# A change to a kernel

A Trainium2 kernel in Tile for eight cores. Each change is traced through the code before it is run; then its result is given, and at the end why.

## The inputs

From the reference program:

~~~python
D_MODEL = 1024
BATCH = 1
SEQ = 256
DEPTH = 1
D_MIX = D_MODEL
D_LRU = D_MIX // 2
N_LRU_BLOCKS = 8
LRU_BLOCK = D_LRU // N_LRU_BLOCKS
CONV_WIDTH = 4
RG_C = 8.0
N_HEADS = 8
HEAD_DIM = (D_MIX - D_LRU) // N_HEADS
D_ATTN = N_HEADS * HEAD_DIM
ROT_DIM = HEAD_DIM // 4
ROPE_THETA = 500000.0
MOBA_BLOCK = 256
MOBA_TOPK = 3
Q_CHUNK = 8
MEM_LEN = 256
N_XHEADS = 4
XHEAD_DIM = D_MODEL // N_XHEADS
N_GROUPS = 4
EXPERTS_PER_GROUP = 8
N_EXPERTS = N_GROUPS * EXPERTS_PER_GROUP
EXPERT_TOPK = 2
D_FF_EXPERT = D_MODEL // 2
MOE_ROWS = 128
D_IN = 2 * D_LRU + 3 * D_ATTN
EPS = 1e-6
kernel_name = 'hymba_rglru_moba_hmoe_block'
~~~

The reference program's inputs, by name, type and shape, before any split over the cores:

~~~text
x: bfloat16 [1, 256, 1024]
mem: bfloat16 [1, 256, 1024]
norm_mix: bfloat16 [1, 1024]
w_in: bfloat16 [1, 1024, 2560]
conv_w: bfloat16 [1, 4, 512]
conv_b: bfloat16 [1, 512]
w_rg: bfloat16 [1, 8, 64, 64]
b_rg: bfloat16 [1, 512]
w_ig: bfloat16 [1, 8, 64, 64]
b_ig: bfloat16 [1, 512]
lru_lambda: bfloat16 [1, 512]
norm_lru_out: bfloat16 [1, 512]
norm_attn_out: bfloat16 [1, 512]
w_out: bfloat16 [1, 1024, 1024]
norm_cross: bfloat16 [1, 1024]
norm_mem: bfloat16 [1, 1024]
w_xq: bfloat16 [1, 1024, 1024]
w_xkv: bfloat16 [1, 1024, 2048]
w_xo: bfloat16 [1, 1024, 1024]
norm_ffn: bfloat16 [1, 1024]
w_router_group: bfloat16 [1, 1024, 4]
b_router_group: bfloat16 [1, 4]
w_router_expert: bfloat16 [1, 1024, 32]
b_router_expert: bfloat16 [1, 32]
w_gate_up: bfloat16 [1, 32, 1024, 1024]
w_down: bfloat16 [1, 32, 512, 1024]
norm_final: bfloat16 [1024]
~~~

## The kernel

This version passes the check below.

~~~python
import numpy as np
import concourse.bass as bass
from concourse import mybir
from concourse.masks import make_identity
BF = mybir.dt.bfloat16
F16 = mybir.dt.float16
F32 = mybir.dt.float32
AF = mybir.ActivationFunctionType
OP = mybir.AluOpType
AX = mybir.AxisListType
EPS = 1e-6
ALL = ("core_a", "core_b", "hbm")
HEAD = ("core_a", "core_b")
CAP = 32
N0, N1, N2, N3 = 17, 8, 7, 7
def input_shard_spec():
    return {
        "conv_w": (None, None, ALL),
        "conv_b": (None, ALL),
        "w_rg": (None, ALL, None, None),
        "b_rg": (None, ALL),
        "w_ig": (None, ALL, None, None),
        "b_ig": (None, ALL),
        "lru_lambda": (None, ALL),
        "norm_lru_out": (None, ALL),
        "norm_attn_out": (None, ALL),
        "w_out": (None, None, ALL),
        "norm_cross": (None, ALL),
        "w_xq": (None, None, HEAD),
        "w_xo": (None, HEAD, None),
        "norm_ffn": (None, ALL),
        "w_router_group": (None, ALL, None),
        "w_router_expert": (None, ALL, None),
        "w_gate_up": (None, ALL, None, None),
        "w_down": (None, ALL, None, None),
        "norm_final": (ALL,),
    }
def _rope_tables():
    inv = 500000.0 ** (-np.arange(0, 16, 2, dtype=np.float32) / 16)
    ang = np.arange(256, dtype=np.float32)[:, None] * inv[None, :].astype(np.float32)
    c, s = np.cos(ang).T, np.sin(ang).T
    return np.concatenate([np.concatenate([c, c], 0), np.concatenate([-s, s], 0)], 1).astype(np.float32)
def kernel(tc, ins, outs):
    nc = tc.nc
    G8 = [list(range(8))]
    act, ts, tt, stt = nc.scalar.activation, nc.vector.tensor_scalar, nc.vector.tensor_tensor, nc.vector.scalar_tensor_tensor
    def dep(inst, on):
        tc.add_manual_dep(inst.ins, on.ins.name, mybir.DependencyInfo(mybir.DependencyClass.Sync, mybir.DependencyReason.DATA), reason="pace")
    def order(inst, on):
        tc.add_manual_dep(inst.ins, on.ins.name, mybir.DependencyInfo(mybir.DependencyClass.NoSync, mybir.DependencyReason.SCHED_ONLY), reason="order")
    ENG = {mybir.EngineType.PE, mybir.EngineType.Activation, mybir.EngineType.DVE, mybir.EngineType.SP}
    with tc.manual_schedule(engines=ENG), tc.tile_pool(name="sb", bufs=1) as sb, tc.tile_pool(name="psum", bufs=6, space=bass.MemoryType.PSUM) as pp, tc.tile_pool(name="psum2", bufs=2, space=bass.MemoryType.PSUM) as pp2:
        SHARE = {'R3': 't1', 'wk': 't1', 'wv': 't2', 'R5': 't2', 'xs': 't3', 'P6': 't3', 'xh': 't4', 'R6': 't4', 'P6b': 't8', 'R6b': 't1', 'xl': 't5', 'R2': 't5', 'mT': 't6', 'R7': 't6', 'mL': 't7', 'ot': 't7', 'W': 't8', 'P2': 't8', 'rope': 't9', 's1': 't9', 'rc': 't10', 'yb': 't10', 'junk2': 't10', 'junk3': 't9', 'dgx': 't20', 'dgm': 't20', 'Wsw': 't11', 'xsel': 't11', 'xp': 't12', 'hs': 't12', 'hb': 't13', 'r1': 't13', 'hT': 't14', 'r2': 't14', 'O': 't15', 'qT': 't15', 'kT': 't16', 'h2gT': 't16', 'wo': 't17', 'R4': 't17', 'ysq': 't18', 'h1gT': 't18'}
        def T(shape, dt, name):
            return sb.tile(shape, dt, name=name, tag=SHARE.get(name, name))
        def PS(dt=F32):
            return pp.tile([128, 512 if dt == F32 else 1024], dt, tag="ps", name="ps")
        def PK(dt=F32):
            return pp2.tile([128, 512 if dt == F32 else 1024], dt, tag="pk", name="pk")
        class InOrder:
            last = None
            def __getattr__(self, name):
                def call(*a, **k):
                    i = getattr(nc.gpsimd, name)(*a, **k)
                    if InOrder.last is not None:
                        order(i, InOrder.last)
                    InOrder.last = i
                    return i
                return call
        gp = InOrder()
        epst = T([128, 1], F32, "epst")
        nc.vector.memset(epst[:], EPS)
        act(epst2 := T([128, 1], F32, "epst2")[:], epst[:], AF.Square)
        pida = nc.scalar.partition_id()
        onesb = T([128, 512], BF, "onesb")
        nc.vector.memset(onesb[:], 1.0)
        pls = pld = gp.dma_start
        ptt, pts = gp.tensor_tensor, gp.tensor_scalar
        lam = T([64, 1], BF, "lam")
        pls(out=lam[:], in_=ins["lru_lambda"][0].rearrange("(c o) -> c o", o=1))
        def ident(t):
            gp.memset(t[:], 0.0)
            gp.affine_select(out=t[:], in_=t[:], compare_op=OP.not_equal, fill=1.0, base=0, pattern=[[-1, 128]], channel_multiplier=1)
        idb = T([128, 128], BF, "idb")
        ident(idb)
        prow = T([8, 128], BF, "prow")
        nc.vector.memset(prow[:], 0.0)
        gmr = T([128, 8], BF, "gmr")
        nc.sync.dma_start(out=gmr[:], in_=ins["norm_mix"][0].rearrange("(p k) -> p k", p=128))
        xs = T([128, 2, 1024], BF, "xs")
        xv = ins["x"][0].rearrange("(h p) d -> p h d", p=128)
        nc.sync.dma_start(out=xs[:, 0], in_=xv[:, 0])
        nc.sync.dma_start(out=xs[:, 1], in_=xv[:, 1])
        W = T([128, 8, 320], BF, "W")
        i_w = []
        wj = ins["w_in"][0].rearrange("(p k) (j c) -> p (k j) c", p=128, j=5)
        for k in (0, 2, 4, 6):
            i_w.append(nc.scalar.dma_start(out=W[:, k:k + 2].rearrange("p k (j c) -> p (k j) c", j=5), in_=wj[:, 5 * k:5 * k + 10, bass.ds(pida * 64, 64)]))
        wrib = T([64, 128], BF, "wrib")
        pls(out=wrib[:, 0:64], in_=ins["w_rg"][0, 0])
        pls(out=wrib[:, 64:128], in_=ins["w_ig"][0, 0])
        gmm = T([128, 8], BF, "gmm")
        pls(out=prow[6:7, 64:128], in_=ins["b_ig"][0:1, :])
        pls(out=prow[7:8, 0:64], in_=ins["norm_lru_out"][0:1, :])
        pls(out=prow[7:8, 64:128], in_=ins["norm_attn_out"][0:1, :])
        id32 = T([128, 128], F32, "id32")
        ident(id32)
        pld(out=gmm[:], in_=ins["norm_mem"][0].rearrange("(p k) -> p k", p=128))
        nhalf = T([128, 8], F32, "nhalf")
        gp.memset(nhalf[:], -0.5)
        rope = T([128, 512], F32, "rope")
        rt = nc.inline_tensor(_rope_tables(), name="ropetab")
        nc.sync.dma_start(out=prow[0:4, 0:64], in_=ins["conv_w"][0])
        nc.sync.dma_start(out=prow[4:5, 0:64], in_=ins["conv_b"][0:1, :])
        nc.sync.dma_start(out=prow[6:7, 0:64], in_=ins["b_rg"][0:1, :])
        nc.vector.memset(rope[:, 0:256], 1.0)
        nc.vector.memset(rope[:, 256:512], 0.0)
        nc.sync.dma_start(out=rope[0:16, :], in_=rt[:, :])
        nc.sync.dma_start(out=rope[64:80, :], in_=rt[:, :])
        prow2 = T([2, 128], BF, "prow2")
        wr = T([128, 36], BF, "wr")
        rb = T([128, 36], BF, "rb")
        gfrow = T([128, 128], BF, "gfrow")
        gzrow = T([128, 128], BF, "gzrow")
        pid = nc.sync.partition_id()
        mh = pid % 2
        ms = T([128, 2, 1024], BF, "ms")
        wk = T([128, 8, 256], BF, "wk")
        wv = T([128, 8, 256], BF, "wv")
        kvv = ins["w_xkv"][0].rearrange("(p k) c -> p k c", p=128)
        hd = (pid // 2) * 256
        wxo = T([128, 2, 1024], BF, "wxo")
        wo = T([128, 8, 128], BF, "wo")
        wov = ins["w_out"][0].rearrange("(h r p) c -> h p r c", h=2, p=64)
        wxq = T([128, 8, 256], BF, "wxq")
        wxqv = ins["w_xq"][0].rearrange("(k p) c -> p k c", p=128)
        wxov = ins["w_xo"][0].rearrange("(k p) c -> p k c", p=128)
        bulk = [(ms[:, 0], ins["mem"][0, bass.ds(mh * 128, 128), :]), (ms[:, 1], ins["mem"][0, bass.ds(128 - mh * 128, 128), :])]
        bulk += [(wk[:, k:k + 4], kvv[:, k:k + 4, bass.ds(hd, 256)]) for k in (0, 4)]
        bulk += [(wv[:, k:k + 4], kvv[:, k:k + 4, bass.ds(hd + 1024, 256)]) for k in (0, 4)]
        bulk += [(wo[0:64], wov[0]), (wo[64:128], wov[1])]
        bulk += [(wxo[:, k], wxov[:, k]) for k in range(2)]
        bulk += [(wxq[:, k:k + 4], wxqv[:, k:k + 4]) for k in (0, 4)]
        wgu = [T([128, 8, 1024], BF, f"wgu{e}") for e in range(4)]
        wdn = [T([128, 4, 1024], BF, f"wdn{e}") for e in range(4)]
        for half in range(2):
            for e in range(4):
                v = ins["w_gate_up"][0, e].rearrange("(k p) f -> p k f", p=128)
                for k2 in range(0, 8, 2):
                    bulk.append((wgu[e][:, k2:k2 + 2, 512 * half:512 * half + 512], v[:, k2:k2 + 2, 512 * half:512 * half + 512]))
        for n in range(2):
            for e in range(4):
                v = ins["w_down"][0, e].rearrange("(k p) f -> p k f", p=128)
                for k in (0, 2):
                    bulk.append((wdn[e][:, k:k + 2, 512 * n:512 * n + 512], v[:, k:k + 2, 512 * n:512 * n + 512]))
        prev = list(i_w)
        bulk = iter(bulk)
        def load(n, after=None):
            for j in range(n):
                x = next(bulk, None)
                if x is None:
                    return
                d = nc.sync.dma_start(out=x[0], in_=x[1])
                if after is not None and j == 0:
                    dep(d, after)
                dep(d, prev[-4])
                prev.append(d)
        load(N0)
        ones32 = T([128, 128], F32, "ones32")
        nc.vector.memset(ones32[:], 1.0)
        Wsw = T([128, 8, 128], BF, "Wsw")
        nc.vector.memset(Wsw[:], 0.0)
        xp = T([64, 259], F32, "xp")
        nc.vector.memset(xp[:, 0:3], 0.0)
        P1f = T([128, 264], F32, "P1")
        P1 = P1f[:].bitcast(BF)
        nc.vector.memset(P1f[:, 256:264], 0.0)
        pidv = nc.vector.partition_id()
        def rsqrt(out, ss, n, cols, tmp):
            gp.tensor_scalar(tmp, ss, 1.0 / n, EPS, OP.mult, OP.add)
            gp.tensor_tensor(out, tmp, nhalf[:, 0:cols], OP.pow)
        def warm(n, src, ncol=512):
            w = PK()
            for _ in range(n):
                nc.tensor.matmul(w[:, 0:ncol], onesb[:, 0:128], src, start=True, stop=True)
        warm(5, onesb[:])
        gmix32 = T([128, 8], F32, "gmix32")
        nc.vector.tensor_copy(gmix32[:], gmr[:])
        junk = T([128, 1024], BF, "junk")
        junk2 = T([128, 1024], BF, "junk2")
        ssx = T([128, 4], F32, "ssx")
        rsx = T([128, 2], F32, "rsx")
        e1 = T([64, 12], F32, "e1")
        xh = T([128, 8, 256], BF, "xh")
        xl = T([128, 8, 256], BF, "xl")
        dgx = T([128, 2, 128], F32, "dgx")
        act(junk[:], xs[:, 0], AF.Square, accum_out=ssx[:, 0:1])
        stt(junk2[:], xs[:, 1], 1.0, xs[:, 1], OP.mult, OP.mult, accum_out=ssx[:, 1:2])
        stt(e1[:, 8:9], lam[:], -1.0, lam[:], OP.mult, OP.min)
        def wswap(k):
            for b in (0, 64):
                gp.tensor_copy(Wsw[:, k, b:b + 8], W[:, k, 128 + b + 8:128 + b + 16])
                gp.tensor_copy(Wsw[:, k, b + 8:b + 16], W[:, k, 128 + b:128 + b + 8])
        rsqrt(rsx[:], ssx[:, 0:2], 1024, 2, ssx[:, 2:4])
        for h in range(2):
            pts(dgx[:, h], id32[:], rsx[:, h:h + 1], None, OP.mult)
        wswap(slice(0, 4))
        wswap(slice(4, 8))
        def split2(pt, k2, g32, hi, lo):
            for k in (k2, k2 + 1):
                act(hi[:, k], pt[:, 256 * (k - k2):256 * (k - k2) + 256], AF.Copy, scale=g32[:, k:k + 1])
            for k in (k2, k2 + 1):
                stt(lo[:, k], pt[:, 256 * (k - k2):256 * (k - k2) + 256], g32[:, k:k + 1], hi[:, k], OP.mult, OP.subtract)
        def tpose2(src, k2):
            pt = PS(BF)
            for k in range(2):
                for h in range(2):
                    nc.tensor.transpose(pt[:, 256 * k + 128 * h:256 * k + 128 * h + 128], src[:, h].rearrange("p (d k) -> p k d", k=8)[:, k2 + k], idb[:])
            return pt
        xpt = [PS(BF) for _ in range(4)]
        for h in range(2):
            for k in range(8):
                nc.tensor.transpose(xpt[k // 2][:, 256 * (k % 2) + 128 * h:256 * (k % 2) + 128 * h + 128], xs[:, h].rearrange("p (d k) -> p k d", k=8)[:, k], idb[:])
        for k in range(0, 8, 2):
            split2(xpt[k // 2], k, gmix32, xh, xl)
            if k == 2:
                act(e1[:, 1:2], e1[:, 8:9], AF.Exp)
        p_lru, p_qk, p_sw, p_v = PS(), PS(), PS(), PS()
        bcx, p_pr = PK(), PK(BF)
        def proj1(dst, wt, k):
            for i, a in enumerate((xh, xl)):
                nc.tensor.matmul(dst[:, 0:256], wt, a[:, k], start=(k == 0 and i == 0), stop=(k == 7 and i == 1))
        for k in range(8):
            proj1(p_lru, W[:, k, 0:128], k)
            if k % 2:
                proj1(p_qk, W[:, k // 2, 128:256], k // 2)
            if k == 5:
                nc.tensor.matmul(bcx[:, 0:256], ones32[:], dgx[:].rearrange("p h t -> p (h t)"), start=True, stop=True)
        nc.tensor.transpose(p_pr[:, 0:8], prow[:], idb[0:8, 0:8])
        for k in range(4, 8):
            proj1(p_qk, W[:, k, 128:256], k)
        for k in range(8):
            proj1(p_sw, Wsw[:, k], k)
        rbc = T([128, 256], F32, "rbc")
        act(rbc[:], bcx[:, 0:256], AF.Copy)
        rc = T([128, 512], F32, "rc")
        r1 = T([128, 256], F32, "r1")
        r2 = T([128, 256], F32, "r2")
        ptt(rc[:, 256:512], rope[:, 256:512], rbc[:], OP.mult)
        ptt(rc[:, 0:256], rope[:, 0:256], rbc[:], OP.mult)
        prm = T([128, 8], F32, "prm")
        nc.vector.tensor_copy(prm[:], p_pr[:, 0:8])
        cw32, cb32 = prm[0:64, 0:4], prm[0:64, 4:5]
        gy = prm[:, 7:8]
        bri = T([128, 1], F32, "bri")
        pts(bri[:], prm[:, 6:7], 0.5, None, OP.mult)
        wri = T([64, 128], F32, "wri")
        gp.tensor_copy(wri[:], wrib[:])
        mask = T([128, 3, 128], F32, "mask")
        gp.memset(mask[:], 0.0)
        for j in (0, 2):
            gp.affine_select(out=mask[:, j], in_=mask[:, j], pattern=[[-1, 128]], compare_op=OP.is_ge, fill=-1e30, base=0, channel_multiplier=1)
        tt(xp[:, 3:259], p_lru[0:64, 0:256], rbc[0:64], OP.mult)
        xc = T([64, 256], F32, "xc")
        act(xc[:], xp[:, 0:256], AF.Identity, bias=cb32, scale=cw32[:, 0:1])
        ts(e1[:, 2:3], e1[:, 1:2], 2.0, None, OP.add)
        nc.vector.reciprocal(e1[:, 2:3], e1[:, 2:3])
        tt(e1[:, 2:3], e1[:, 2:3], e1[:, 1:2], OP.mult)
        tt(e1[:, 3:4], e1[:, 2:3], e1[:, 2:3], OP.mult)
        ts(e1[:, 4:5], e1[:, 3:4], 2.0 / 3, 2.0, OP.mult, OP.add)
        tt(e1[:, 4:5], e1[:, 4:5], e1[:, 2:3], OP.mult)
        act(e1[:, 5:6], e1[:, 4:5], AF.Tanh, scale=0.5)
        ts(e1[:, 7:8], lam[:], -1.0, 0.0, OP.mult, OP.max)
        ts(e1[:, 3:4], e1[:, 3:4], -0.5, 0.5, OP.mult, OP.add)
        for j in range(1, 4):
            stt(xc[:], xp[:, j:j + 256], cw32[:, j:j + 1], xc[:], OP.mult, OP.add)
        nc.vector.reciprocal(e1[:, 3:4], e1[:, 3:4])
        tt(e1[:, 6:7], e1[:, 2:3], e1[:, 5:6], OP.subtract)
        tt(e1[:, 6:7], e1[:, 6:7], e1[:, 3:4], OP.mult)
        tt(e1[:, 4:5], e1[:, 4:5], e1[:, 6:7], OP.add)
        tt(e1[:, 4:5], e1[:, 4:5], e1[:, 7:8], OP.add)
        sp4 = T([64, 2], F32, "sp4")
        ts(sp4[:, 0:1], e1[:, 4:5], 4.0, None, OP.mult)
        ts(sp4[:, 1:2], e1[:, 4:5], -4.0, None, OP.mult)
        qT = T([64, 256], F32, "qT")
        kT = T([64, 256], F32, "kT")
        tt(r1[:], p_qk[:, 0:256], rc[:, 0:256], OP.mult)
        tt(r2[:], p_sw[:, 0:256], rc[:, 256:512], OP.mult)
        tt(qT[:], r1[0:64], r2[0:64], OP.add)
        tt(kT[:], r1[64:128], r2[64:128], OP.add)
        g = T([64, 256], F32, "g")
        tt(g[:], p_lru[64:128, 0:256], rbc[64:128], OP.mult)
        ssm = T([128, 4], F32, "ssm")
        rsm = T([128, 2], F32, "rsm")
        act(junk[:], ms[:, 0], AF.Square, accum_out=ssm[:, 0:1])
        g2 = T([64, 256], F32, "g2")
        ptt(g2[:], g[:], g[:], OP.mult)
        pts(g2[:], g2[:], 0.044715, 1.0, OP.mult, OP.add)
        ptt(g2[:], g2[:], g[:], OP.mult)
        gmem32 = T([128, 8], F32, "gmem32")
        gp.tensor_copy(gmem32[:], gmm[:])
        pld(out=prow2[0:1, :], in_=ins["norm_cross"][0:1, :])
        pld(out=prow2[1:2, :], in_=ins["norm_ffn"][0:1, :])
        pld(out=wr[:, 0:4], in_=ins["w_router_group"][0])
        pld(out=wr[:, 4:36], in_=ins["w_router_expert"][0])
        pld(out=rb[:, 0:4], in_=ins["b_router_group"][0].partition_broadcast(128))
        pld(out=rb[:, 4:36], in_=ins["b_router_expert"][0].partition_broadcast(128))
        pld(out=gfrow[:], in_=ins["norm_ffn"][0].partition_broadcast(128))
        pld(out=gzrow[:], in_=ins["norm_final"][:].partition_broadcast(128))
        p_g, p_s = PS(), PS()
        nc.tensor.matmul(p_g[:, 0:256], wri[:], xc[:], start=True, stop=True)
        for h in range(2):
            for k in range(8):
                for i, a in enumerate((xh, xl)):
                    nc.tensor.matmul(p_v[:, 64 * h:64 * h + 64], a[:, k, 128 * h:128 * h + 128], W[:, k, 256:320], start=(k == 0 and i == 0), stop=(k == 7 and i == 1))
        nc.tensor.matmul(p_s[:, 0:128], qT[:, 0:128], kT[:, 0:128], start=True, stop=True)
        nc.tensor.matmul(p_s[:, 128:384], qT[:, 128:256], kT[:], start=True, stop=True)
        pk = (PK(), PK())
        mpt = [tpose2(ms, k) for k in (0, 2, 4, 6)]
        tr = T([64, 256], F32, "tr")
        ti = T([64, 256], F32, "ti")
        act(tr[:], p_g[0:64, 0:256], AF.Tanh, bias=bri[0:64], scale=0.5)
        act(ti[:], p_g[64:128, 0:256], AF.Tanh, bias=bri[64:128], scale=0.5)
        av = T([64, 256], F32, "av")
        th_ = T([64, 256], F32, "th_")
        act(av[:], tr[:], AF.Exp, bias=sp4[:, 1:2], scale=sp4[:, 1:2])
        act(th_[:], tr[:], AF.Tanh, bias=sp4[:, 0:1], scale=sp4[:, 0:1])
        sm = T([128, 384], F32, "sm")
        mx = T([128, 6], F32, "mx")
        blks = ((0, 128), (128, 384))
        stt(sm[:], p_s[:, 0:384], 0.125, mask[:].rearrange("p a b -> p (a b)"), OP.mult, OP.add)
        for i, (a, b) in enumerate(blks):
            nc.vector.reduce_max(mx[:, i:i + 1], sm[:, a:b], AX.X, negate=True)
            act(sm[:, a:b], sm[:, a:b], AF.Exp, bias=mx[:, i:i + 1], accum_out=mx[:, 2 + i:3 + i])
        act(g2[:], g2[:], AF.Tanh, scale=0.7978845608028654)
        a2 = T([64, 256], F32, "a2")
        tt(a2[:], av[:], av[:], OP.mult)
        stt(a2[:], a2[:], 1.0, th_[:], OP.add, OP.mult)
        act(a2[:], a2[:], AF.Sqrt)
        stt(ti[:], ti[:], 1.0, xc[:], OP.add, OP.mult)
        dg = T([128, 2, 128], F32, "dg")
        nc.vector.reciprocal(mx[:, 4:6], mx[:, 2:4])
        for i in range(2):
            ts(dg[:, i], id32[:], mx[:, 4 + i:5 + i], None, OP.mult)
        v32 = T([128, 2, 64], F32, "v32")
        for h in range(2):
            ts(v32[:, h], p_v[:, 64 * h:64 * h + 64], rsx[:, h:h + 1], None, OP.mult)
        p_t = PS()
        for i in range(3):
            nc.tensor.matmul(p_t[:, 128 * i:128 * i + 128], sm[:, 128 * i:128 * i + 128], dg[:, min(i, 1)], start=True, stop=True)
        pT = T([128, 3, 128], F32, "pT")
        nc.vector.tensor_copy(pT[:].rearrange("p a b -> p (a b)"), p_t[:, 0:384])
        stt(g2[:], g2[:], 1.0, g[:], OP.add, OP.mult)
        p_y = PS()
        pyv = p_y[64:128]
        nc.tensor.matmul(pyv[:, 0:128], v32[:, 0], pT[:, 0], start=True, stop=True)
        nc.tensor.matmul(pyv[:, 128:256], v32[:, 0], pT[:, 1], start=True, stop=False)
        nc.tensor.matmul(pyv[:, 128:256], v32[:, 1], pT[:, 2], start=False, stop=True)
        ysq = T([128, 256], F32, "ysq")
        R1t = T([128, 8 * 264], F32, "R1")
        R1f = R1t[:].rearrange("p (r f) -> p r f", r=8)
        R1 = R1t[:].bitcast(BF).rearrange("p (r f) -> p r f", r=8)
        p_n = p_y[:, 256:260]
        def sumsq(a):
            for j in range(4):
                nc.tensor.matmul(p_n[a:a + 64, j:j + 1], ysq[a:a + 64, 64 * j:64 * j + 64], ones32[a:a + 64, 0:1], start=True, stop=True)
        stt(ti[:], ti[:], 0.5, a2[:], OP.mult, OP.mult)
        hs = T([64, 256], F32, "hs")
        nc.vector.tensor_tensor_scan(hs[:], av[:], ti[:], 0.0, OP.mult, OP.add)
        act(P1[64:128, 0:256], pyv[:, 0:256], AF.Copy, scale=gy[64:128])
        act(ysq[64:128], pyv[:, 0:256], AF.Square)
        Y = T([64, 256], F32, "Y")
        stt(Y[:], hs[:], 0.5, g2[:], OP.mult, OP.mult)
        stt(P1[64:128, 256:512], pyv[:, 0:256], gy[64:128], P1[64:128, 0:256], OP.mult, OP.subtract)
        sumsq(64)
        act(P1f[64:128, 256:260], p_n[64:128, 0:4], AF.Copy)
        ts(P1[0:64, 0:256], Y[:], gy[0:64], None, OP.mult)
        act(ysq[0:64], Y[:], AF.Square)
        stt(P1[0:64, 256:512], Y[:], gy[0:64], P1[0:64, 0:256], OP.mult, OP.subtract)
        sumsq(0)
        i_P1 = act(P1f[0:64, 256:260], p_n[0:64, 0:4], AF.Copy)
        def exchange(dst, src, **pat):
            with tc.collective(replica_groups=G8, shared_outs=[dst[:]], sems=1) as cc:
                (r,) = cc.sems
                inc = cc.remote_dma_broadcast_einops(dst[:], src[:], remote_sem=r, **pat)
                cc.wait_inc(r, inc, acquire=[dst[:]])
        with tc.collective(replica_groups=G8, shared_outs=[R1f[:]], sems=2) as cc:
            ra, rl = cc.sems
            ia = cc.remote_dma_broadcast_einops(R1f[64:128], P1f[64:128], remote_sem=ra, repeat="R p f -> S p R f")
            il = cc.remote_dma_broadcast_einops(R1f[0:64], P1f[0:64], remote_sem=rl, repeat="R p f -> S p R f")
            cc.wait_inc(ra, ia, acquire=[R1f[64:128]])
            cc.wait_inc(rl, il, acquire=[R1f[0:64]])
        load(N1, i_P1)
        mT = T([128, 8, 256], BF, "mT")
        mL = T([128, 8, 256], BF, "mL")
        bcm = p_t
        act(junk[:], ms[:, 1], AF.Square, accum_out=ssm[:, 1:2])
        rsqrt(rsm[:], ssm[:, 0:2], 1024, 2, ssm[:, 2:4])
        dgm = T([128, 2, 128], F32, "dgm")
        for h in range(2):
            pts(dgm[:, h], id32[:], rsm[:, h:h + 1], None, OP.mult)
        kx = T([128, 2, 256], F32, "kx")
        vx = T([128, 2, 128], F16, "vx")
        for k in range(0, 8, 2):
            split2(mpt[k // 2], k, gmem32, mT, mL)
            for kk in (k, k + 1):
                for i, m in enumerate((mT, mL)):
                    for b in range(2):
                        nc.tensor.matmul(pk[b][:, 0:256], wk[:, kk, 128 * b:128 * b + 128], m[:, kk], start=(kk == 0 and i == 0), stop=(kk == 7 and i == 1))
        nc.tensor.matmul(bcm[:, 0:256], ones32[:], dgm[:].rearrange("p h t -> p (h t)"), start=True, stop=True)
        mbc = T([128, 256], F32, "mbc")
        act(mbc[:], bcm[:, 0:256], AF.Copy)
        xown = T([128, 2, 128], BF, "xown")
        nc.vector.tensor_copy(xown[:], xs[:, :, bass.ds(pidv * 128, 128)])
        prm2 = T([128, 2], F32, "prm2")
        nc.tensor.matmul(p_t[:, 256:258], prow2[:], idb[0:2, 0:2], start=True, stop=True)
        nc.vector.tensor_copy(prm2[:], p_t[:, 256:258])
        gc, gf = prm2[:, 0:1], prm2[:, 1:2]
        PV = T([128, 8, 128], F16, "PV")
        VO = T([128, 8, 128], F16, "VO")
        ssy = T([128, 8], F32, "ssy")
        rsy = T([128, 4], F32, "rsy")
        for j, a in ((1, 64), (0, 0)):
            for t in range(2):
                nc.vector.reduce_sum(ssy[64 * t:64 * t + 64, j:j + 3:2], R1f[a:a + 64, :, 256 + t:260:2].rearrange("p r f -> p f r"), AX.X)
        rsqrt(rsy[:], ssy[:, 0:4], 512, 4, ssy[:, 4:8])
        h1 = T([128, 2, 128], F32, "h1")
        ss1 = T([128, 2], F32, "ss1")
        P2t = T([128, 8 * 129], F32, "P2")
        P2 = P2t[:].bitcast(BF).rearrange("p (a b f) -> p a b f", a=4, b=2)
        P2f = P2t[:].rearrange("p (a b f) -> p a b f", a=4, b=2)
        h1gT = T([128, 256], F32, "h1gT")
        pLA = [[PS(), PS()] for h in range(2)]
        for a in (64, 0):
            for h in range(2):
                for R in range(8):
                    for i in range(2):
                        c0 = 256 * i + 128 * h
                        nc.tensor.matmul(pLA[h][a // 64][:, 0:128], R1[a:a + 64, R, c0:c0 + 128], wo[a:a + 64, R, :], start=(R == 0 and i == 0), stop=(R == 7 and i == 1))
        p_h = [PS(), PS()]
        for h in range(2):
            stt(h1[:, h], pLA[h][1][:, 0:128], rsy[:, 2 * h + 1:2 * h + 2], xown[:, h], OP.mult, OP.add)
        for h in range(2):
            stt(h1[:, h], pLA[h][0][:, 0:128], rsy[:, 2 * h:2 * h + 1], h1[:, h], OP.mult, OP.add)
            nc.tensor.transpose(p_h[h][:, 0:128], h1[:, h], id32[:])
        for h in range(2):
            act(junk[:, 0:128], h1[:, h], AF.Square, accum_out=P2f[:, 0, h, 128:129])
            ts(P2[:, 0, h, 0:128], p_h[h][:, 0:128], gc, None, OP.mult)
            stt(P2[:, 0, h, 128:256], p_h[h][:, 0:128], gc, P2[:, 0, h, 0:128], OP.mult, OP.subtract)
            nc.vector.tensor_copy(P2f[:, 1, h], P2f[:, 0, h])
            nc.scalar.copy(P2f[:, 2, h], P2f[:, 0, h])
            i_P2 = gp.tensor_copy(P2f[:, 3, h], P2f[:, 0, h])
        for h in range(2):
            act(h1gT[:, 128 * h:128 * h + 128], p_h[h][:, 0:128], AF.Copy, scale=gf)
        R2t = T([128, 8 * 129], F32, "R2")
        R2f = R2t[:].rearrange("p (r f) -> p r f", r=8)
        R2 = R2t[:].bitcast(BF).rearrange("p (r f) -> p r f", r=8)
        P2s = P2t[:].rearrange("p (a f) -> p a f", a=8)
        exchange(R2f, P2s, rearrange="R p S f -> S p R f")
        load(N2, i_P2)
        act(e1[:, 0:1], e1[:, 1:2], AF.Exp)
        for b in range(2):
            tt(kx[:, b], pk[b][:, 0:256], mbc[:], OP.mult)
        pv = PS()
        for b in range(2):
            for k in range(8):
                for i, m in enumerate((mT, mL)):
                    nc.tensor.matmul(pv[:, 128 * b:128 * b + 128], wv[:, k, 128 * b:128 * b + 128], m[:, k, 0:128], start=(k == 0 and i == 0), stop=(k == 7 and i == 1))
        tt(vx[:], pv[:, 0:256].rearrange("p (b m) -> p b m", b=2), mbc[:, 0:128].unsqueeze(1).to_broadcast([128, 2, 128]), OP.mult)
        for n in range(2):
            po = PS()
            for b in range(2):
                nc.tensor.matmul(po[:], vx[:, b], wxo[:, b, 512 * n:512 * n + 512], start=(b == 0), stop=(b == 1))
            act(PV[:, 4 * n:4 * n + 4].rearrange("p a b -> p (a b)"), po[:], AF.Copy)
        p_q = PS()
        for b in range(2):
            for R in range(8):
                for i in range(2):
                    nc.tensor.matmul(p_q[:, 128 * b:128 * b + 128], wxq[:, R, 128 * b:128 * b + 128], R2[:, R, 128 * i:128 * i + 128], start=(R == 0 and i == 0), stop=(R == 7 and i == 1))
        qx = T([128, 2, 128], F32, "qx")
        ssq = T([128, 6], F32, "ssq")
        nc.vector.reduce_sum(ssq[:, 0:1], R2f[:, :, 128:129].rearrange("p r f -> p f r"), AX.X)
        rsqrt(ssq[:, 2:3], ssq[:, 0:1], 1024, 1, ssq[:, 1:2])
        gp.tensor_scalar(ssq[:, 3:4], ssq[:, 2:3], 1.0 / 16, None, OP.mult)
        exchange(VO, PV, rearrange="R p S f -> S p R f")
        p_x = PS()
        for b in range(2):
            (act(qx[:, b], p_q[:, 128 * b:128 * b + 128], AF.Copy) if b == 0 else nc.vector.tensor_copy(qx[:, b], p_q[:, 128 * b:128 * b + 128]))
        for b in range(2):
            nc.tensor.matmul(p_x[:, 0:256], qx[:, b], kx[:, b], start=(b == 0), stop=(b == 1))
        mxx = T([128, 4], F32, "mxx")
        nc.vector.reduce_max(mxx[:, 0:1], p_x[:, 0:256], AX.X, negate=True)
        tt(mxx[:, 1:2], mxx[:, 0:1], ssq[:, 3:4], OP.mult)
        px = T([128, 256], F16, "px")
        act(px[:], p_x[:, 0:256], AF.Exp, bias=mxx[:, 1:2], scale=ssq[:, 3:4], accum_out=mxx[:, 2:3])
        nc.vector.reciprocal(mxx[:, 3:4], mxx[:, 2:3])
        dgq = T([128, 128], F16, "dgq")
        ts(dgq[:], id32[:], mxx[:, 3:4], None, OP.mult)
        p_p = PS()
        for b in range(2):
            nc.tensor.matmul(p_p[:, 128 * b:128 * b + 128], px[:, 128 * b:128 * b + 128], dgq[:], start=True, stop=True)
        P3 = T([128, 256], F16, "P3")
        i_P3 = act(P3[:], p_p[:, 0:256], AF.Copy)
        R3 = T([128, 8, 256], F16, "R3")
        exchange(R3, P3, repeat="R p f -> S p R f")
        load(N3, i_P3)
        warm(10, onesb[:])
        triu = T([128, 128], BF, "triu")
        gp.affine_select(out=triu[:], in_=onesb[:, 0:128], pattern=[[1, 128]], compare_op=OP.is_gt, fill=0.0, base=0, channel_multiplier=-1)
        iot = T([128, CAP], F32, "iot")
        gp.iota(iot[:], pattern=[[1, CAP]], base=0, channel_multiplier=0, allow_small_or_imprecise_dtypes=True)
        wr32 = T([128, 36], F32, "wr32")
        gp.tensor_copy(wr32[:], wr[:])
        p_2T, p_2N = PS(), PS()
        for tr_, p_2 in ((True, p_2T), (False, p_2N)):
            for th in range(2):
                for hd_ in range(4):
                    for j in range(2):
                        a, b = VO[:, 2 * hd_ + j, :], R3[:, 2 * hd_ + th, 128 * (j ^ th):128 * (j ^ th) + 128]
                        if not tr_:
                            a, b = b, a
                        nc.tensor.matmul(p_2[:, 128 * th:128 * th + 128], a, b, start=(hd_ == 0 and j == 0), stop=(hd_ == 3 and j == 1))
        h2gT = T([128, 256], F32, "h2gT")
        h2 = T([128, 2, 128], F32, "h2")
        h1f, h2f = h1[:].rearrange("p a b -> p (a b)"), h2[:].rearrange("p a b -> p (a b)")
        P4 = T([128, 2, 37], F32, "P4")
        stt(h2gT[:], p_2T[:, 0:256], gf, h1gT[:], OP.mult, OP.add)
        for h in range(2):
            tt(h2[:, h], p_2N[:, 128 * h:128 * h + 128], h1[:, h], OP.add)
        act(junk[:, 0:128], h2[:, 0], AF.Square, accum_out=P4[:, 0, 36:37])
        junk3 = T([128, 128], BF, "junk3")
        stt(junk3[:], h2[:, 1], 1.0, h2[:, 1], OP.mult, OP.mult, accum_out=P4[:, 1, 36:37])
        p_r = PS()
        for h in range(2):
            nc.tensor.matmul(p_r[:, 36 * h:36 * h + 36], h2gT[:, 128 * h:128 * h + 128], wr32[:], start=True, stop=True)
        warm(14, onesb[:])
        i_P4 = act(P4[:, :, 0:36], p_r[:, 0:72].rearrange("p (h e) -> p h e", h=2), AF.Copy)
        R4 = T([128, 8, 74], F32, "R4")
        P4m = P4[:].rearrange("p h e -> p (h e)")
        with tc.collective(replica_groups=G8, shared_outs=[R4[:]], sems=1) as cc:
            (r,) = cc.sems
            inc = cc.remote_dma_broadcast_einops(R4[:], P4m, remote_sem=r, repeat="R p f -> S p R f")
            cc.wait_inc(r, inc, acquire=[R4[:]])
        P5 = T([128, 2, 128], BF, "P5")
        tt(P5[:], h2[:], gfrow[:].unsqueeze(1).to_broadcast([128, 2, 128]), OP.mult)
        R5 = T([128, 8, 2, 128], BF, "R5")
        load(100, i_P4)
        exchange(R5, P5, repeat="R p h f -> S p R h f")
        lg = T([128, 2, 37], F32, "lg")
        nc.vector.reduce_sum(lg[:].rearrange("p h e -> p (h e)"), R4[:].rearrange("p r f -> p f r"), AX.X)
        rs2 = T([128, 2, 2], F32, "rs2")
        gp.tensor_scalar(rs2[:, :, 0:1], lg[:, :, 36:37], 1.0 / 1024, EPS, OP.mult, OP.add)
        gp.tensor_tensor(rs2[:, :, 1:2], rs2[:, :, 0:1], nhalf[:, 0:2].unsqueeze(2), OP.pow)
        L = T([128, 2, 36], F32, "L")
        for h in range(2):
            stt(L[:, h], lg[:, h, 0:36], rs2[:, h, 1:2], rb[:], OP.mult, OP.add)
        gl, el = L[:, :, 0:4], L[:, :, 4:36].rearrange("p h (g e) -> p h g e", g=4)
        bc = lambda ap, n: ap.to_broadcast([128, 2, n])
        rt_ = T([128, 2, 16], F32, "rt_")
        gd = T([128, 2, 4], F32, "gd")
        ge = T([128, 2, 4], F32, "ge")
        m1 = T([128, 2, 4], F32, "m1")
        ed = T([128, 2, 4, 8], F32, "ed")
        e2 = T([128, 2, 4, 8], F32, "e2")
        m2 = T([128, 2, 4], F32, "m2")
        w2 = T([128, 2, 4], F32, "w2")
        sel = T([128, 2, 4, 8], F32, "sel")
        nc.vector.reduce_max(m1[:], el, AX.X)
        nc.vector.reduce_max(rt_[:, :, 0], gl, AX.X)
        tt(ed[:], el, m1[:].unsqueeze(3).to_broadcast([128, 2, 4, 8]), OP.subtract)
        tt(gd[:], gl, bc(rt_[:, :, 0:1], 4), OP.subtract)
        act(ge[:], gd[:], AF.Exp)
        ts(e2[:], ed[:], 0.0, -1e30, OP.is_ge, OP.mult)
        ts(gd[:], gd[:], 0.0, None, OP.is_ge)
        tt(e2[:], e2[:], ed[:], OP.add)
        nc.vector.reduce_sum(rt_[:, :, 1], ge[:], AX.X)
        nc.vector.reduce_max(m2[:], e2[:], AX.X)
        act(w2[:], m2[:], AF.Exp)
        nc.vector.reciprocal(rt_[:, :, 2], rt_[:, :, 1])
        tt(sel[:], ed[:], m2[:].unsqueeze(3).to_broadcast([128, 2, 4, 8]), OP.is_ge)
        act(ed[:], ed[:], AF.Exp)
        ts(w2[:], w2[:], 1.0, None, OP.add)
        tt(sel[:], sel[:], gd[:].unsqueeze(3).to_broadcast([128, 2, 4, 8]), OP.mult)
        nc.vector.reciprocal(w2[:], w2[:])
        Mo = T([128, 2, 4], F32, "Mo")
        Go = T([128, 2, 4], F32, "Go")
        Mb = T([128, 2, 4], BF, "Mb")
        Ma = T([128, 2, 32], BF, "Ma")
        nc.vector.tensor_copy(Mb[:], sel[:].rearrange("p h g e -> p h (g e)")[:, :, bass.ds(pidv * 4, 4)])
        nc.vector.tensor_copy(Mo[:], sel[:].rearrange("p h g e -> p h (g e)")[:, :, bass.ds(pidv * 4, 4)])
        p_c = PS()
        nc.tensor.matmul(p_c[:, 0:4], triu[:], Mb[:, 0], start=True, stop=True)
        nc.tensor.matmul(p_c[:, 4:8], triu[:], Mb[:, 1], start=True, stop=False)
        nc.tensor.matmul(p_c[:, 4:8], onesb[:, 0:128], Mb[:, 0], start=False, stop=True)
        pos = T([128, 2, 4], F32, "pos")
        cnt = T([128, 2], F32, "cnt")
        cnti = T([128, 1], mybir.dt.int32, "cnti")
        nc.vector.tensor_copy(Ma[:], sel[:].rearrange("p h g e -> p h (g e)"))
        ts(pos[:], Mo[:], -1000.0, 1000.0, OP.mult, OP.add)
        for h in range(2):
            nc.tensor.matmul(p_c[:, 8:40], onesb[:, 0:128], Ma[:, h], start=(h == 0), stop=(h == 1))
        tt(w2[:], w2[:], bc(rt_[:, :, 2:3], 4), OP.mult)
        tt(ed[:], ed[:], w2[:].unsqueeze(3).to_broadcast([128, 2, 4, 8]), OP.mult)
        tt(pos[:], pos[:], p_c[:, 0:8].rearrange("p (h e) -> p h e", h=2), OP.add)
        P6 = T([128, 8, 2, 128], BF, "P6")
        P6b = T([128, 8, 2, 128], BF, "P6b")
        R6b = T([128, 8, 2, 128], BF, "R6b")
        O = T([128, 8, CAP], F32, "O")
        Og = T([128, 8, CAP], BF, "Og")
        Ow = T([128, 2, 128], BF, "Ow")
        GT = T([128, 256], BF, "GT")
        xsel = T([128, 8, 128], BF, "xsel")
        s1 = T([128, 512], F32, "s1")
        hb = T([128, 512], BF, "hb")
        hT = T([128, 4, 128], BF, "hT")
        yb = T([128, 1024], BF, "yb")
        def experts(first):
            tt(O[:], iot[:].unsqueeze(1).to_broadcast([128, 8, CAP]), pos[:].rearrange("p h e -> p (h e)").unsqueeze(2).to_broadcast([128, 8, CAP]), OP.is_equal)
            for h in range(2):
                ts(Ow[:, h], O[:, 4 * h:4 * h + 4].rearrange("p e s -> p (e s)"), rs2[:, h, 1:2], None, OP.mult)
            if first:
                nc.vector.tensor_copy(Go[:], ed[:].rearrange("p h g e -> p h (g e)")[:, :, bass.ds(pidv * 4, 4)])
                nc.vector.reduce_max(cnt[:, 0:1], p_c[:, 8:40], AX.X)
                nc.vector.tensor_copy(cnti[:], cnt[:, 0:1])
            stt(Og[:], O[:], 0.5, Go[:].rearrange("p h e -> p (h e)").unsqueeze(2).to_broadcast([128, 8, CAP]), OP.mult, OP.mult)
            if first:
                warm(6, R5[:, 0:2].rearrange("p a h f -> p (a h f)"))
            pxs = (PS(), PS())
            for R in range(8):
                for h in range(2):
                    nc.tensor.matmul(pxs[R // 4][:, 128 * (R % 4):128 * (R % 4) + 128], R5[:, R, h], Ow[:, h], start=(h == 0), stop=(h == 1))
            nc.scalar.copy(xsel[:, 0:4].rearrange("p a b -> p (a b)"), pxs[0][:])
            nc.vector.tensor_copy(xsel[:, 4:8].rearrange("p a b -> p (a b)"), pxs[1][:])
            pt = PS(BF)
            for h in range(2):
                nc.tensor.transpose(pt[:, 128 * h:128 * h + 128], Og[:, 4 * h:4 * h + 4].rearrange("p e s -> p (e s)"), idb[:])
            nc.scalar.copy(GT[:], pt[:, 0:256])
            pg, pu = PS(), PS()
            for n, pd in ((0, pg), (1, pu)):
                for k in range(8):
                    for e in range(4):
                        nc.tensor.matmul(pd[32 * e:32 * e + 32, :], xsel[:, k, 32 * e:32 * e + 32], wgu[e][:, k, 512 * n:512 * n + 512], start=(k == 0), stop=(k == 7), tile_position=(0, 32 * e))
            for n in (0, 256):
                act(s1[:, n:n + 256], pg[:, n:n + 256], AF.Tanh, scale=0.5)
                stt(s1[:, n:n + 256], s1[:, n:n + 256], 1.0, pg[:, n:n + 256], OP.add, OP.mult)
            ph = PS(BF)
            for n in (0, 256):
                tt(hb[:, n:n + 256], s1[:, n:n + 256], pu[:, n:n + 256], OP.mult)
                for k in (n // 128, n // 128 + 1):
                    nc.tensor.transpose(ph[:, 128 * k:128 * k + 128], hb[:, 128 * k:128 * k + 128], idb[:])
                nc.scalar.copy(hT[:, n // 128:n // 128 + 2].rearrange("p a b -> p (a b)"), ph[:, n:n + 256])
            for n in range(2):
                pd = PS()
                for k in range(4):
                    for e in range(4):
                        nc.tensor.matmul(pd[32 * e:32 * e + 32, :], hT[:, k, 32 * e:32 * e + 32], wdn[e][:, k, 512 * n:512 * n + 512], start=(k == 0), stop=(k == 3), tile_position=(0, 32 * e))
                nc.vector.tensor_copy(yb[:, 512 * n:512 * n + 256], pd[:, 0:256])
                nc.scalar.copy(yb[:, 512 * n + 256:512 * n + 512], pd[:, 256:512])
            for n in range(2):
                for h in range(2):
                    pd = PS()
                    nc.tensor.matmul(pd[:], GT[:, 128 * h:128 * h + 128], yb[:, 512 * n:512 * n + 512], start=True, stop=True)
                    src = pd[:].rearrange("p (c f) -> p c f", c=4)
                    dst = (P6 if first else P6b)[:, 4 * n:4 * n + 4, h]
                    if h == 0:
                        nc.vector.tensor_copy(dst, src)
                    else:
                        nc.scalar.copy(dst, src)
        experts(True)
        R6 = T([128, 8, 2, 128], BF, "R6")
        with tc.collective(replica_groups=G8, shared_outs=[R6[:]], sems=1) as cc:
            (r,) = cc.sems
            inc = cc.remote_dma_broadcast_einops(R6[:], P6[:], remote_sem=r, rearrange="R p S h f -> S p R h f")
            cc.wait_inc(r, inc, acquire=[R6[:]])
        def total(R, dst):
            for h in range(2):
                p_f = PS()
                for r in range(8):
                    nc.tensor.matmul(p_f[:, 0:128], idb[:], R[:, r, h], start=(r == 0), stop=(r == 7))
                tt(dst[:, h], p_f[:, 0:128], h2[:, h], OP.add)
        nmax = nc.values_load(cnti[0:1, 0:1], min_val=0, max_val=256)
        with tc.If(nmax > CAP):
            with tc.For_i(CAP, nmax, CAP):
                nc.vector.tensor_scalar(pos[:], pos[:], -float(CAP), None, OP.add)
                experts(False)
                exchange(R6b, P6b, rearrange="R p S h f -> S p R h f")
                total(R6b, h2)
        h3 = T([128, 2, 128], F32, "h3")
        P7f = T([128, 130], F32, "P7")
        P7 = P7f[:].bitcast(BF)
        total(R6, h3)
        for h in range(2):
            act(junk[:, 0:128], h3[:, h], AF.Square, accum_out=P7f[:, 128 + h:129 + h])
        tt(P7[:, 0:256].rearrange("p (h f) -> p h f", h=2), h3[:], gzrow[:].unsqueeze(1).to_broadcast([128, 2, 128]), OP.mult)
        R7t = T([128, 8 * 130], F32, "R7")
        R7f = R7t[:].rearrange("p (r f) -> p r f", r=8)
        R7 = R7t[:].bitcast(BF).rearrange("p (r f) -> p r f", r=8)
        act(junk[:, 0:1], epst[:], AF.Sqrt)
        exchange(R7f, P7f, repeat="R p f -> S p R f")
        ss7 = T([128, 6], F32, "ss7")
        nc.vector.reduce_sum(ss7[:, 0:2], R7f[:, :, 128:130].rearrange("p r f -> p f r"), AX.X)
        act(ss7[:, 2:4], ss7[:, 0:2], AF.Sqrt, bias=epst[:], scale=1.0 / 1024)
        nc.vector.reciprocal(ss7[:, 4:6], ss7[:, 2:4])
        ot = T([128, 2, 8, 128], BF, "ot")
        ov = outs[0][0].rearrange("(h p) d -> p h d", p=128)
        for q, (h, b) in enumerate(((0, 0), (0, 4), (1, 0), (1, 4))):
            o, i = ot[:, h, b:b + 4], R7[:, b:b + 4, 128 * h:128 * h + 128]
            if q == 1:
                act(o, i, AF.Copy, scale=ss7[:, 4 + h:5 + h])
            else:
                ts(o, i, ss7[:, 4 + h:5 + h], None, OP.mult)
        for q, (h, b) in enumerate(((0, 0), (1, 0), (1, 4), (0, 4))):
            (nc.scalar if q == 3 else nc.sync).dma_start(out=ov[:, h, 128 * b:128 * b + 512], in_=ot[:, h, b:b + 4].rearrange("p a b -> p (a b)"))
~~~

## The check

Each version is built for the chip and then run in the instruction-level simulator with its race detector on. The run must end, and the outputs must be finite and agree with the reference within bounds. A version can fail by a data race, a semaphore race, a deadlock, NaN or inf, wrong values, a read of memory that it has not written, or a refusal by the build. The simulator fills memory that was never written with NaN and refuses most reads of bytes that still belong to an earlier tile. Tile gives a tile its slot at its first write; tiles of one tag take their slots in the order in which the code first writes them, while other ready work may be reordered; a deadlock over slots is found when the kernel is built.

## Change 1, to the kernel above

~~~diff
--- before.py
+++ after.py
@@ -39,7 +39,7 @@
     inv = 500000.0 ** (-np.arange(0, 16, 2, dtype=np.float32) / 16)
     ang = np.arange(256, dtype=np.float32)[:, None] * inv[None, :].astype(np.float32)
     c, s = np.cos(ang).T, np.sin(ang).T
-    return np.concatenate([np.concatenate([c, c], 0), np.concatenate([-s, s], 0)], 1).astype(np.float32)
+    return np.tile(np.concatenate([np.concatenate([c, c], 0), np.concatenate([-s, s], 0)], 1), (2, 1)).astype(np.float32)
 def kernel(tc, ins, outs):
     nc = tc.nc
     G8 = [list(range(8))]
@@ -70,8 +70,9 @@
         gp = InOrder()
         epst = T([128, 1], F32, "epst")
         nc.vector.memset(epst[:], EPS)
-        act(epst2 := T([128, 1], F32, "epst2")[:], epst[:], AF.Square)
         pida = nc.scalar.partition_id()
+        epst2 = T([128, 1], F32, "epst2")
+        act(epst2[:], epst[:], AF.Square)
         onesb = T([128, 512], BF, "onesb")
         nc.vector.memset(onesb[:], 1.0)
         pls = pld = gp.dma_start
@@ -86,11 +87,11 @@
         prow = T([8, 128], BF, "prow")
         nc.vector.memset(prow[:], 0.0)
         gmr = T([128, 8], BF, "gmr")
-        nc.sync.dma_start(out=gmr[:], in_=ins["norm_mix"][0].rearrange("(p k) -> p k", p=128))
         xs = T([128, 2, 1024], BF, "xs")
         xv = ins["x"][0].rearrange("(h p) d -> p h d", p=128)
         nc.sync.dma_start(out=xs[:, 0], in_=xv[:, 0])
         nc.sync.dma_start(out=xs[:, 1], in_=xv[:, 1])
+        nc.sync.dma_start(out=gmr[:], in_=ins["norm_mix"][0].rearrange("(p k) -> p k", p=128))
         W = T([128, 8, 320], BF, "W")
         i_w = []
         wj = ins["w_in"][0].rearrange("(p k) (j c) -> p (k j) c", p=128, j=5)
@@ -110,13 +111,12 @@
         gp.memset(nhalf[:], -0.5)
         rope = T([128, 512], F32, "rope")
         rt = nc.inline_tensor(_rope_tables(), name="ropetab")
+        nc.vector.memset(rope[:, 0:256], 1.0)
+        nc.vector.memset(rope[:, 256:512], 0.0)
+        nc.sync.dma_start(out=rope[:].rearrange("(a p) f -> a p f", a=2)[:, 0:16], in_=rt[:, :].rearrange("(a p) f -> a p f", a=2))
         nc.sync.dma_start(out=prow[0:4, 0:64], in_=ins["conv_w"][0])
         nc.sync.dma_start(out=prow[4:5, 0:64], in_=ins["conv_b"][0:1, :])
         nc.sync.dma_start(out=prow[6:7, 0:64], in_=ins["b_rg"][0:1, :])
-        nc.vector.memset(rope[:, 0:256], 1.0)
-        nc.vector.memset(rope[:, 256:512], 0.0)
-        nc.sync.dma_start(out=rope[0:16, :], in_=rt[:, :])
-        nc.sync.dma_start(out=rope[64:80, :], in_=rt[:, :])
         prow2 = T([2, 128], BF, "prow2")
         wr = T([128, 36], BF, "wr")
         rb = T([128, 36], BF, "rb")
@@ -225,6 +225,7 @@
             split2(xpt[k // 2], k, gmix32, xh, xl)
             if k == 2:
                 act(e1[:, 1:2], e1[:, 8:9], AF.Exp)
+        warm(2, onesb[:])
         p_lru, p_qk, p_sw, p_v = PS(), PS(), PS(), PS()
         bcx, p_pr = PK(), PK(BF)
         def proj1(dst, wt, k):
~~~

### Trace

1. Hunks in order.
 - `_rope_tables` now returns `np.tile(..., (2, 1))`, so (32, 512) instead of (16, 512).
 - `epst2` becomes a named tile, and its Square moves after `nc.scalar.partition_id()`.
 - The `gmr` load moves behind the two `xs` loads on SP.
 - The two `rope` memsets move ahead of the three `prow` loads. The loads into `rope[0:16]` and `rope[64:80]` become one DMA over `rope[:].rearrange("(a p) f -> a p f", a=2)[:, 0:16]`.
 - `warm(2, onesb[:])` is added before `p_lru`. It takes one more tile of tag `pk` and issues two matmuls.

2. `epst2`: does a later line use the old walrus-bound access pattern? No later line names `epst2`. The Square reads `epst`, which `nc.vector.memset(epst[:], EPS)` writes earlier. Shape [128, 1] and tag `epst2` are unchanged. `pida` feeds only the `W` loads, which still follow it.

3. `gmr`: does its reader now run before its load? The reader is `nc.vector.tensor_copy(gmix32[:], gmr[:])`, after `warm(5, ...)` in the code. The load still precedes it, so the tracked read-after-write dependence carries the DMA completion. The `xs` readers name `xs` itself. `prev = list(i_w)` holds only the four `W` loads, so the pacing index `prev[-4]` does not move.

4. Warm-up slots. Tag `pk` has two slots.
 - In first-write order the first six tiles are the warm(5) tile, the warm(2) tile, `bcx`, `p_pr`, then the two tiles of `pk`.
 - They alternate slots 0, 1, 0, 1, 0, 1. `bcx` waits for the five matmuls, and `p_pr` for the two new ones; all are earlier on TensorE.
 - `pk[0]` needs `act(rbc[:], bcx[:, 0:256], AF.Copy)` done, and `pk[1]` needs `nc.vector.tensor_copy(prm[:], p_pr[:, 0:8])` done. Neither reader depends on the later `pk` matmuls, so no cycle forms.
 - Each warm output is [128, 512] fp32, one 2 KiB bank. `start=True` clears only that bank, where no other group is open. The operand `onesb` was set by a memset near the start.

5. TensorE neighbours: the transposes into `xpt` come before, and `proj1` into `p_lru` comes after. `p_lru` through `p_v` use tag `ps`, whose six slots the warm-up does not touch. The four `xpt` tiles still release after `split2`, independently of the new matmuls.

6. `rope` ordering: can the DMA overtake the memsets? Both memsets cover `rope` and come before the `dma_start`, so the tracked write-after-write dependence holds the DMA. The `prow` loads now queue on SP behind a DMA that waits for VectorE. The VectorE instructions in front are memsets with no wait on SP, so this costs only time.

7. Shapes of the merged DMA.
 - Destination: 128 splits into a=2, p=64, sliced to 16, giving (2, 16, 512).
 - Source: 32 splits into (2, 16, 512). Rows 0–15 and 16–31 are equal copies.
 - The count is 16,384 elements on each side and the dtype is fp32 on both, so HWDGE need not cast.
 - Intended trips: a=0, p=0 is partition 0; a=0, p=15 is partition 15; a=1, p=0 is partition 64; a=1, p=15 is partition 79.

8. Is that SBUF pattern legal in its partition steps? In rows, the destination is [64, 2], [1, 16], with 512 contiguous elements last. Dim 0 moves by 64 partitions and dim 1 by one whole partition. The Trainium skill's page "DMA: Bandwidth & Descriptors" says that an SBUF-side pattern whose non-leading dim steps whole partitions builds and runs, but mis-addresses: the partition comes from dim 0 only, and later steps run inside that partition's row. The exemption for a destination walked through a DGE shape register has no printed support here.

9. Following that rule by hand:
 - a=0, p=0 writes partition 0, bytes 0–2047 of `rope`, correctly.
 - a=0, p=1 writes partition 0 again, 2048 bytes further along, past the tile's row.
 - a=0, p=15 lands 30,720 bytes beyond the start in partition 0.
 - The a=1 trips do the same in partition 64.
 - Partitions 1–15 and 65–79 keep cos = 1 and sin = 0 from the memsets.

10. Consumers: `ptt(rc[:, 0:256], rope[:, 0:256], rbc[:], OP.mult)` and its sine twin feed `r1`, `r2`, `qT` and `kT`. With fifteen of the sixteen rotary rows unrotated on each side, attention scores are finite but wrong. The 30 KiB of overrun also falls on neighbouring tiles in partitions 0 and 64, and the tracker sees no such access. Which tiles those are depends on addresses that are not printed.

11. Weighing: the epsilon, `gmr` and warm-up edits close on their dependences and slots. The merged rope load is the one fault found. If the simulator applies the chip's partition rule, unrotated q and k rows give wrong values, with an overrun race or a bounds complaint as the less likely report. If it resolves the pattern by flat indexing, partitions 0–15 and 64–79 receive the same table as before and the run would end clean. The forecast leans to wrong values, with real doubt about that addressing.

Verdict before the run: it gives wrong values (chance of passing: 45 in 100).

### Result

The version read memory that it had not written, or went out of bounds.

~~~text
concourse.bass_interp.WorkerFailure: Worker process crashed during simulation: 1 (exit code 1), 2 (exit code 1), 3 (exit code 1), 4 (exit code 1), 5 (exit code 1), 6 (exit code 1), 7 (exit code 1), 8 (exit code 1)
Worker 1 raised ValueError: rope_147: access pattern [[32768, 2], [1, 8192]] at element offset 0, with 4-byte elements, spans bytes [0, 32768) of each partition, counted from the tensor's first byte there, but the tensor's bytes there are [0, 2048). On trn2 a run past the end does not wrap into the next partition: it lands on whatever is allocated after the tensor in the same one. Keep the access inside the tensor, or allocate one tensor that covers the whole range
(The other workers' errors are in this exception's `raised`, and on stderr.)
~~~

## Trying a fix

Steps 7 to 9 already found this fault. The message's [32768, 2] is dim 0, 64 rows of 512 elements; [1, 8192] is 16 rows of 512 run together, 32768 bytes in one partition, against the 2048 bytes of `rope`. The fault is the single rearranged DMA. A repair needs one DMA per block of 16 partitions, each with partitions in dim 0 alone.

~~~diff
--- before.py
+++ after.py
@@ -114,5 +114,6 @@
         nc.vector.memset(rope[:, 0:256], 1.0)
         nc.vector.memset(rope[:, 256:512], 0.0)
-        nc.sync.dma_start(out=rope[:].rearrange("(a p) f -> a p f", a=2)[:, 0:16], in_=rt[:, :].rearrange("(a p) f -> a p f", a=2))
+        nc.sync.dma_start(out=rope[0:16, :], in_=rt[0:16, :])
+        nc.sync.dma_start(out=rope[64:80, :], in_=rt[16:32, :])
         nc.sync.dma_start(out=prow[0:4, 0:64], in_=ins["conv_w"][0])
         nc.sync.dma_start(out=prow[4:5, 0:64], in_=ins["conv_b"][0:1, :])
~~~

Each load now moves 16 rows of 512 fp32 elements, steps partitions in dim 0 only and stays inside the 2048 bytes per partition. Both halves of the tiled table are equal, so partitions 0 to 15 and 64 to 79 hold what the passing kernel loaded. Both memsets still precede the loads. The remaining risk is a fault that the crash hid in the two extra warm-up matmuls or the moved `gmr` load; their slots and dependences close by the trace. Chance of passing: 94 in 100.

The patched version passed the check.

The pass confirms that two loads with partitions in dim 0 alone end the refusal, and that nothing else in the change fails this check; the patched version was not run on a chip. The patch cures the fault and adds no order. It gives up the single merged DMA, the part of the change at fault. The try says that a repair needs one DMA per block of 16 partitions, which is stricter than the rule: by the rule, one DMA of a 128-row table that also holds the ones and zeros of the memsets could fill `rope[:]` with partitions in dim 0 alone. That form was not run. The doubled table stays, though both halves are equal and `rt[0:16, :]` would serve both loads. No other printed line merges partition ranges this way.

## Why change 1 failed

The rule, given by the page "DMA: Bandwidth & Descriptors" of the Trainium skill, is that on the SBUF side of a DMA the partition comes from dim 0 alone and later steps run inside that partition's row; the page exempts only a destination walked through a DGE shape register. The span in the message is counted in this way, and the message adds that a run past the end of the tensor does not wrap into the next partition. Before the change, `rope[0:16, :]` and `rope[64:80, :]` each had the partition as dim 0, which kept every row inside the tile.

A chip would be harmed too: the skill page reports that such a DMA builds, runs and puts data in unrelated SBUF bytes.

The trace in hindsight. Steps 8 and 9 reached the cause and the overrun. Step 11 went wrong in turning this into a forecast. It ranked "unrotated q and k rows give wrong values" first and called "a bounds complaint" less likely, and the verdict gave the version 45 in 100 to pass, with flat indexing as the case in which the run would end clean. Nothing checked supported that order. Step 9's own numbers put the access far past a 2048-byte row, and the simulator refuses such an access before any output is compared.

Step 10's claim that "the tracker sees no such access" rests on nothing printed, and no overwritten neighbour shows in the run: the message gives the span and refuses it. The wrong attention scores of step 10 were not seen, because the run ended in the refusal.

Steps 2 to 4 hold: the patched version passed with the `epst2`, `gmr` and warm-up edits in place.

To carry over. When two loads into separate partition ranges are merged into one DMA by a rearranged SBUF view, check that only dim 0 steps partitions, outside the exemption above, and compare the bytes the later dims span with the tile's row. A span past the row is an out-of-bounds access first, before any question of wrong values.
